# Matmul order in the split-precision projection loop, and the step at which deferred transposed writes are emitted

A Trainium2 kernel in Tile, reviewed for correctness before it was run.

## The reference

~~~python
import math
import jax, jax.numpy as jnp
from jax import lax
import numpy as np
D_MODEL = 2048
BATCH = 1
SEQ = 256
DEPTH = 1
RNN_WIDTH = D_MODEL
RNN_BLOCKS = 16
RNN_BLOCK = RNN_WIDTH // RNN_BLOCKS
CONV_WIDTH = 4
RG_C = 8.0
HEAD_DIM = 128
ATTN_HEADS = D_MODEL // HEAD_DIM
KV_HEADS = 4
GROUPS = ATTN_HEADS // KV_HEADS
Q_WIDTH = ATTN_HEADS * HEAD_DIM
KV_WIDTH = KV_HEADS * HEAD_DIM
IDX_HEADS = 16
IDX_DIM = 64
IDX_Q_WIDTH = IDX_HEADS * IDX_DIM
TOPK_MAX = 256
Q_BLOCK = 128
NUM_BUCKETS = 32
MAX_DISTANCE = 128
D_FF = 5504
RMS_EPS = 1e-6
IN_SPLITS = (RNN_WIDTH, RNN_WIDTH, Q_WIDTH, KV_WIDTH, KV_WIDTH, IDX_Q_WIDTH, IDX_DIM, IDX_HEADS, D_MODEL, D_MODEL)
N_IN = 2 * RNN_WIDTH + Q_WIDTH + 2 * KV_WIDTH + IDX_Q_WIDTH + IDX_DIM + IDX_HEADS + 2 * D_MODEL
kernel_name = "hybrid_rglru_dsa_macaron"
def rms_norm(x, g):
    xf = x.astype(jnp.float32)
    y = xf * lax.rsqrt(jnp.mean(xf * xf, axis=-1, keepdims=True) + RMS_EPS)
    return (y * g.astype(jnp.float32)).astype(x.dtype)
def swiglu(x, w_gate, w_up, w_down):
    return (jax.nn.silu(x @ w_gate) * (x @ w_up)) @ w_down
def causal_depthwise_conv(x, w, b):
    s = x.shape[1]
    xp = jnp.pad(x, ((0, 0), (CONV_WIDTH - 1, 0), (0, 0)))
    y = b
    for k in range(CONV_WIDTH):
        y = y + xp[:, k:k + s] * w[k]
    return y
def rg_lru(x, w_a, b_a, w_x, b_x, lam):
    bsz, s, w = x.shape
    xb = x.reshape(bsz, s, RNN_BLOCKS, RNN_BLOCK)
    r = jax.nn.sigmoid(jnp.einsum('bsnc,ncd->bsnd', xb, w_a).reshape(bsz, s, w) + b_a).astype(jnp.float32)
    i = jax.nn.sigmoid(jnp.einsum('bsnc,ncd->bsnd', xb, w_x).reshape(bsz, s, w) + b_x).astype(jnp.float32)
    log_a = -RG_C * r * jax.nn.softplus(-lam.astype(jnp.float32))
    a = jnp.exp(log_a)
    mult = jnp.sqrt(-jnp.expm1(2.0 * log_a))
    u = mult * (i * x.astype(jnp.float32))
    def combine(left, right):
        a_l, b_l = left
        a_r, b_r = right
        return a_l * a_r, a_r * b_l + b_r
    _, h = lax.associative_scan(combine, (a, u), axis=1)
    return h.astype(x.dtype)
def t5_causal_bucket(rel):
    n = jnp.maximum(rel, 0)
    max_exact = NUM_BUCKETS // 2
    nf = jnp.maximum(n, 1).astype(jnp.float32)
    large = max_exact + (jnp.log(nf / max_exact) / math.log(MAX_DISTANCE / max_exact)
                         * (NUM_BUCKETS - max_exact)).astype(jnp.int32)
    large = jnp.minimum(large, NUM_BUCKETS - 1)
    return jnp.where(n < max_exact, n, large)
def dsa_attention(q, k, v, iq, ik, iw, rel_bias):
    bsz, s, _ = q.shape
    k_top = min(TOPK_MAX, s // 4)
    nb = s // Q_BLOCK
    k = k.reshape(bsz, s, KV_HEADS, HEAD_DIM)
    v = v.reshape(bsz, s, KV_HEADS, HEAD_DIM)
    q_blk = jnp.moveaxis(q.reshape(bsz, nb, Q_BLOCK, KV_HEADS, GROUPS, HEAD_DIM), 1, 0)
    iq_blk = jnp.moveaxis(iq.reshape(bsz, nb, Q_BLOCK, IDX_HEADS, IDX_DIM), 1, 0)
    iw_blk = jnp.moveaxis((iw * (IDX_HEADS ** -0.5)).reshape(bsz, nb, Q_BLOCK, IDX_HEADS), 1, 0)
    pos_blk = jnp.arange(s, dtype=jnp.int32).reshape(nb, Q_BLOCK)
    key_pos = jnp.arange(s, dtype=jnp.int32)
    scale = HEAD_DIM ** -0.5
    idx_scale = IDX_DIM ** -0.5
    def block_fn(args):
        qb, iqb, iwb, pos = args
        dots = jnp.einsum('bqhd,bsd->bqhs', iqb, ik).astype(jnp.float32) * idx_scale
        scores = jnp.einsum('bqhs,bqh->bqs', jax.nn.relu(dots), iwb.astype(jnp.float32))
        causal = key_pos[None, None, :] <= pos[None, :, None]
        scores = jnp.where(causal, scores, -jnp.inf)
        _, idx = lax.top_k(scores, k_top)
        kg = jax.vmap(lambda kb, ib: kb[ib])(k, idx)
        vg = jax.vmap(lambda vb, ib: vb[ib])(v, idx)
        logits = jnp.einsum('bqhgd,bqshd->bqhgs', qb, kg).astype(jnp.float32) * scale
        rel = pos[None, :, None] - idx
        bias = rel_bias[t5_causal_bucket(rel)].astype(jnp.float32)
        bias = jnp.transpose(bias.reshape(bsz, Q_BLOCK, k_top, KV_HEADS, GROUPS), (0, 1, 3, 4, 2))
        valid = (rel >= 0)[:, :, None, None, :]
        logits = jnp.where(valid, logits + bias, jnp.finfo(jnp.float32).min)
        p = jax.nn.softmax(logits, axis=-1).astype(vg.dtype)
        out = jnp.einsum('bqhgs,bqshd->bqhgd', p, vg)
        return out.reshape(bsz, Q_BLOCK, Q_WIDTH)
    outs = lax.map(block_fn, (q_blk, iq_blk, iw_blk, pos_blk))
    return jnp.moveaxis(outs, 0, 1).reshape(bsz, s, Q_WIDTH)
def hybrid_mixer(h, w_in, conv_w, conv_b, rg_w_a, rg_b_a, rg_w_x, rg_b_x, rg_lambda,
                 rel_bias, w_proj_rnn, w_proj_attn, w_out):
    proj = h @ w_in
    split_pts = [int(p) for p in np.cumsum(IN_SPLITS)[:-1]]
    rx, rgate, q, k, v, iq, ik, iw, g_rnn, g_attn = jnp.split(proj, split_pts, axis=-1)
    xc = causal_depthwise_conv(rx, conv_w, conv_b)
    y_rnn = rg_lru(xc, rg_w_a, rg_b_a, rg_w_x, rg_b_x, rg_lambda) * jax.nn.gelu(rgate)
    y_attn = dsa_attention(q, k, v, iq, ik, iw, rel_bias)
    merged = (jax.nn.sigmoid(g_rnn) * (y_rnn @ w_proj_rnn)
              + jax.nn.sigmoid(g_attn) * (y_attn @ w_proj_attn))
    return merged @ w_out
def setup_inputs(seed: int = 0) -> dict:
    key = jax.random.key(seed)
    ks = jax.random.split(key, 24)
    f32 = jnp.float32
    def nrm(k, shape, fan_in):
        return jax.random.normal(k, shape, f32) * (fan_in ** -0.5)
    def gain(k, shape):
        return 1.0 + 0.02 * jax.random.normal(k, shape, f32)
    u = jax.random.uniform(ks[13], (DEPTH, RNN_WIDTH), f32, 0.9, 0.999)
    a_base = u ** (1.0 / RG_C)
    rg_lambda = jnp.log(a_base) - jnp.log1p(-a_base)
    return {
        "x": jax.random.normal(ks[0], (BATCH, SEQ, D_MODEL), f32),
        "ffn1_norm": gain(ks[1], (DEPTH, D_MODEL)),
        "ffn1_w_gate": nrm(ks[2], (DEPTH, D_MODEL, D_FF), D_MODEL),
        "ffn1_w_up": nrm(ks[3], (DEPTH, D_MODEL, D_FF), D_MODEL),
        "ffn1_w_down": nrm(ks[4], (DEPTH, D_FF, D_MODEL), D_FF),
        "mix_norm": gain(ks[5], (DEPTH, D_MODEL)),
        "w_in": nrm(ks[6], (DEPTH, D_MODEL, N_IN), D_MODEL),
        "conv_w": nrm(ks[7], (DEPTH, CONV_WIDTH, RNN_WIDTH), CONV_WIDTH),
        "conv_b": 0.01 * jax.random.normal(ks[8], (DEPTH, RNN_WIDTH), f32),
        "rg_w_a": nrm(ks[9], (DEPTH, RNN_BLOCKS, RNN_BLOCK, RNN_BLOCK), RNN_BLOCK),
        "rg_b_a": 0.01 * jax.random.normal(ks[10], (DEPTH, RNN_WIDTH), f32),
        "rg_w_x": nrm(ks[11], (DEPTH, RNN_BLOCKS, RNN_BLOCK, RNN_BLOCK), RNN_BLOCK),
        "rg_b_x": 0.01 * jax.random.normal(ks[12], (DEPTH, RNN_WIDTH), f32),
        "rg_lambda": rg_lambda,
        "rel_bias": 0.5 * jax.random.normal(ks[14], (NUM_BUCKETS, ATTN_HEADS), f32),
        "w_proj_rnn": nrm(ks[15], (DEPTH, RNN_WIDTH, D_MODEL), RNN_WIDTH),
        "w_proj_attn": nrm(ks[16], (DEPTH, Q_WIDTH, D_MODEL), Q_WIDTH),
        "w_out": nrm(ks[17], (DEPTH, D_MODEL, D_MODEL), D_MODEL),
        "ffn2_norm": gain(ks[18], (DEPTH, D_MODEL)),
        "ffn2_w_gate": nrm(ks[19], (DEPTH, D_MODEL, D_FF), D_MODEL),
        "ffn2_w_up": nrm(ks[20], (DEPTH, D_MODEL, D_FF), D_MODEL),
        "ffn2_w_down": nrm(ks[21], (DEPTH, D_FF, D_MODEL), D_FF),
        "final_norm": gain(ks[22], (D_MODEL,)),
    }
def reference(x, ffn1_norm, ffn1_w_gate, ffn1_w_up, ffn1_w_down, mix_norm, w_in, conv_w, conv_b,
              rg_w_a, rg_b_a, rg_w_x, rg_b_x, rg_lambda, rel_bias, w_proj_rnn, w_proj_attn, w_out,
              ffn2_norm, ffn2_w_gate, ffn2_w_up, ffn2_w_down, final_norm):
    for l in range(DEPTH):
        x = x + 0.5 * swiglu(rms_norm(x, ffn1_norm[l]), ffn1_w_gate[l], ffn1_w_up[l], ffn1_w_down[l])
        x = x + hybrid_mixer(rms_norm(x, mix_norm[l]), w_in[l], conv_w[l], conv_b[l],
                             rg_w_a[l], rg_b_a[l], rg_w_x[l], rg_b_x[l], rg_lambda[l],
                             rel_bias, w_proj_rnn[l], w_proj_attn[l], w_out[l])
        x = x + 0.5 * swiglu(rms_norm(x, ffn2_norm[l]), ffn2_w_gate[l], ffn2_w_up[l], ffn2_w_down[l])
    return rms_norm(x, final_norm)
_drawn_inputs = setup_inputs
def setup_inputs(seed=0):
    import zlib
    import numpy as np
    out = dict(_drawn_inputs(seed))
    spreads = {}
    factors = {'ffn1_norm': 4.319,
     'mix_norm': 3.5,
     'conv_b': 4.41,
     'rg_b_a': 58.002,
     'rg_b_x': 47.651,
     'ffn2_norm': 7.378,
     'final_norm': 8.006}
    for name, (base, spread) in spreads.items():
        noise = np.random.default_rng([zlib.crc32(name.encode()), seed]).standard_normal(out[name].shape)
        drawn = base * np.exp(spread * noise) if base else spread * noise
        out[name] = __import__('jax').numpy.asarray(drawn.astype(out[name].dtype))
    for name, factor in factors.items():
        out[name] = (out[name] * factor).astype(out[name].dtype)
    return out
~~~

## The kernel before

This version passed the check below.

~~~python
import itertools
import math
from contextlib import ExitStack
import numpy as np
import concourse.bass as bass
import concourse.tile as tile
from concourse import mybir
from concourse._compat import with_exitstack
F32 = mybir.dt.float32
F32R = mybir.dt.float32r
U16 = mybir.dt.uint16
AF = mybir.ActivationFunctionType
ALU = mybir.AluOpType
PSUM = bass.MemoryType.PSUM
DRAM = bass.MemoryType.DRAM
P = 128
D = 2048
S = 256
KT = D // P
DFF = 5504
NF = DFF // P
HEADS = 16
KVH = 4
GROUP = HEADS // KVH
IDXH = 16
TOPK = 64
CONV = 4
NBUCKET = 32
MAXDIST = 128
EPS = 1e-6
SCALE = P ** -0.5
IDX_SCALE = (IDXH ** -0.5) * (64 ** -0.5)
G = 8
T2 = 9
SOON = 7
AFTER = 11
IDLE = 8
BIG = 1e30
LOWEST = -3.0e38
C = 4 * P
NC = D // C
KW = (80 + KVH * P) // 2
WHOLE = DFF // C * C
TAKEN = -3.4e38
@with_exitstack
def hybrid_layer(ctx: ExitStack, tc: tile.TileContext, a, out):
    nc = tc.nc
    V, A, T, GP = nc.vector, nc.scalar, nc.tensor, nc.gpsimd
    const = ctx.enter_context(tc.tile_pool(name="const", bufs=1))
    hlp = ctx.enter_context(tc.tile_pool(name="hlp", bufs=4))
    big = ctx.enter_context(tc.tile_pool(name="big", bufs=1))
    wraw = ctx.enter_context(tc.tile_pool(name="wraw", bufs=3))
    wsp = ctx.enter_context(tc.tile_pool(name="wsp", bufs=3))
    tmp = ctx.enter_context(tc.tile_pool(name="tmp", bufs=2))
    dram = ctx.enter_context(tc.tile_pool(name="dram", bufs=1, space=DRAM))
    mm = ctx.enter_context(tc.tile_pool(name="mm", bufs=5, space=PSUM))
    aux = ctx.enter_context(tc.tile_pool(name="aux", bufs=3, space=PSUM))
    def t2(name, width=2 * S):
        return tmp.tile([P, 2 * S], F32, name=name, tag="t2", bufs=T2)[:, :width]
    def split(hi, lo, src, scale=None):
        if scale is None:
            A.activation(hi, src, AF.Copy)
            V.tensor_tensor(lo, src, hi.bitcast(F32), op=ALU.subtract)
        else:
            A.activation(hi, src, AF.Copy, scale=scale)
            V.scalar_tensor_tensor(lo, src, scale, hi.bitcast(F32), op0=ALU.mult, op1=ALU.subtract)
    class Stream:
        def __init__(self, src, width=P, rest=None):
            self.ahead, self.left = [], []
            self.loads = [(src, i, width) for i in range(src.shape[0])]
            if rest is not None:
                self.loads += [(rest, i, rest.shape[2] // 2) for i in range(rest.shape[0])]
        def load(self, parts=1, queues=None):
            src, at, width = self.loads.pop(0)
            raw = wraw.tile([P, G * P], F32, name="raw")
            n = src.shape[2] // parts
            for i in range(parts):
                (queues[i] if queues else nc.sync).dma_start(raw[:, i * n:(i + 1) * n], src[at, :, i * n:(i + 1) * n])
            self.ahead.append((raw, n, parts, width))
        def pop(self):
            if not self.left:
                if not self.ahead:
                    self.load()
                raw, n, parts, width = self.ahead.pop(0)
                hi = wsp.tile([P, G * P], F32R, name="whi")
                lo = wsp.tile([P, G * P], F32R, name="wlo")
                for i in range(0, parts * n, n):
                    split(hi[:, i:i + n], lo[:, i:i + n], raw[:, i:i + n])
                self.left = [(hi[:, i:i + width], lo[:, i:i + width]) for i in range(0, parts * n, width)]
            return self.left.pop(0)
    def psum():
        return mm.tile([P, 2 * S], F32, name="mm")
    soon, later = [], []
    def settle(todo):
        while todo:
            todo.pop(0)()
    def wide(ps, w, k0, k1, kts, xs, apart=0):
        def half(t, k, hi, lo):
            x, o = xs(k), ps[t][:, :hi.shape[1]]
            xh, xl = x[:, t * P:(t + 1) * P], x[:, S + t * P:S + (t + 1) * P]
            T.matmul(o, xh, hi, start=(k == 0), stop=False)
            T.matmul(o, xh, lo, start=False, stop=False)
            T.matmul(o, xl, hi, start=False, stop=(k == kts - 1))
        for k in range(k0, k1 - apart):
            parts = w.pop()
            for t in range(2):
                half(t, k, *parts)
            if k == SOON:
                settle(soon)
            if k == AFTER:
                settle(later)
        rest = [(k, w.pop()) for k in range(k1 - apart, k1)]
        for t in range(2):
            for k, parts in rest:
                half(t, k, *parts)
    def chunk(w, kts, xs, apart=0, each=None, ps=None):
        ps = (psum(), psum()) if ps is None else ps
        step = kts if each is None else 4
        for k in range(0, kts, step):
            wide(ps, w, k, k + step, kts, xs, apart if k + step == kts else 0)
            if each is not None:
                each()
        return ps
    def crossed(src, dst=None, tiles=4, into=None):
        n = tiles * P
        planes = []
        for t in range(2):
            pl = t2("pl").bitcast(U16)[:, :2 * n]
            V.tensor_copy(pl.rearrange("p (h c) -> p h c", h=2), src(t).bitcast(U16).rearrange("p (c h) -> p h c", h=2))
            tr = t2("tr").bitcast(U16)[:, :2 * n]
            nc.sync.dma_start(tr.rearrange("p (b s) -> p b s", s=P), pl, transpose=True)
            planes.append(tr)
        def words():
            for t, tr in enumerate(planes):
                w = t2("ht", n).rearrange("p (i s) -> p i s", s=P) if into is None else into(t)
                V.tensor_copy(w.bitcast(U16).rearrange("p i (s h) -> p i s h", h=2),
                              tr.rearrange("p (h i s) -> p i s h", h=2, s=P))
                if dst is not None:
                    dst(t, w)
        later.append(words)
    def turned(src, dst, tiles=4):
        for i in range(0, tiles, 2):
            n = min(2, tiles - i)
            pt = aux.tile([P, 2 * S], F32, name="aux")
            for j in range(n):
                for t in range(2):
                    T.transpose(pt[:, j * S + t * P:j * S + (t + 1) * P], src(t, i + j), ident)
            dst(i, n, pt.rearrange("p (j s) -> p j s", j=2)[:, :n, :])
    def whole(hl):
        return lambda k: hl[:, k, :]
    def held(ps):
        z = tmp.tile([P, 1], F32, name="zero")
        V.tensor_scalar(z, ps[:, :1], 0.0, 0.0, op0=ALU.is_gt, op1=ALU.mult)
        return z
    class Norm:
        def __init__(self, name):
            self.name = name + "r"
            self.parts = const.tile([P, NC, 2], F32, name=name)
        def add(self, t, c, x):
            A.activation(t2("sq"), x, AF.Square, accum_out=self.parts[:, c, t:t + 1])
        def sums(self):
            n = const.tile([P, 6], F32, name=self.name)
            v, s, r = n[:, 0:2], n[:, 2:4], n[:, 4:6]
            q = self.parts
            V.tensor_tensor(q[:, 0:2, :], q[:, 0:2, :], q[:, 2:4, :], op=ALU.add)
            V.tensor_tensor(v, q[:, 0, :], q[:, 1, :], op=ALU.add)
            V.tensor_scalar(v, v, 1.0 / D, EPS, op0=ALU.mult, op1=ALU.add)
            self.r = self.root(v, s, r)
        def most(self):
            q = self.parts
            V.tensor_tensor(q[:, 0, :], q[:, 0, :], q[:, 1, :], op=ALU.add)
            V.scalar_tensor_tensor(q[:, 0, :], q[:, 0, :], D * EPS, q[:, 2, :], op0=ALU.add, op1=ALU.add)
            A.activation(q[:, 1, :], q[:, 0, :], AF.Sqrt)
        def rest(self, t):
            n = tmp.tile([P, 4], F32, name="nr")
            v, s, r = n[:, 0:1], n[:, 1:2], n[:, 2:3]
            q = self.parts
            V.tensor_scalar(v, q[:, NC - 1, t:t + 1], q[:, 0, t:t + 1], 1.0 / D, op0=ALU.add, op1=ALU.mult)
            return self.root(v, s, r)
        def root(self, v, s, r):
            A.activation(s, v, AF.Sqrt)
            V.reciprocal(r, s)
            V.tensor_tensor(s, r, r, op=ALU.mult)
            V.scalar_tensor_tensor(s, s, -0.5, v, op0=ALU.mult, op1=ALU.mult)
            V.scalar_tensor_tensor(r, s, 1.5, r, op0=ALU.add, op1=ALU.mult)
            return r
    def hl_tile(name, dtype=F32R, shape=(P, KT, 2 * S)):
        return hlp.tile(list(shape), dtype, name=name, tag="hl")
    ones = const.tile([P, P], F32, name="ones")
    GP.memset(ones, 1.0)
    warm = const.tile([P, 1], F32, name="warm")
    A.activation(warm, ones[:, :1], AF.Copy)
    idle = aux.tile([P, 2 * S], F32, name="aux")
    for _ in range(IDLE):
        T.matmul(idle[:, :P], ones, ones, start=True, stop=True)
    vecs = const.tile([P, 7, KT], F32, name="vecs")
    G1, GM, G2, CB, BA, BX, LAM = (vecs[:, i, :] for i in range(7))
    def ffn(wg, wu, wd, xhl, norm, finish, opening=None, early=None):
        hs = []
        xs = whole(xhl)
        for j in range(0, NF, 4):
            if j % KT == 0:
                hs.append(hl_tile("h"))
            if j == 0:
                pg, pu = (psum(), psum()), (psum(), psum())
                for k in range(0, KT, 2):
                    if opening is not None:
                        opening(k)
                    wide(pg, wg, k, k + 2, KT, xs)
                    wide(pu, wu, k, k + 2, KT, xs)
                first = lambda pg=pg, pu=pu: hidden(0, 4, pg, pu, wu, xs, norm, hs[0])
                if opening is None:
                    norm.sums()
                    first()
                continue
            if j == 4 and opening is not None:
                pg = chunk(wg, KT, xs, each=opened(first), ps=(psum(), aux.tile([P, 2 * S], F32, name="aux")))
            else:
                pg = chunk(wg, KT, xs)
            hidden(j, min(4, NF - j), pg, None, wu, xs, norm, hs[-1])
            if early is not None and j in (4, 8):
                early(j, pg[0])
        for c in range(NC):
            finish(c, chunk(wd, NF, lambda k: hs[k // KT][:, k % KT, :], 4 * (c == NC - 1)))
    def hidden(j, tiles, pg, pu, wu, xs, norm, hl):
        n = tiles * P
        h = [t2("h"), t2("h")]
        for t in range(2):
            A.activation(h[t][:, :n], pg[t][:, :n], AF.Silu, scale=norm.r[:, t:t + 1])
        if pu is None:
            pu = chunk(wu, KT, xs)
        for t in range(2):
            V.scalar_tensor_tensor(h[t][:, :n], pu[t][:, :n], norm.r[:, t:t + 1], h[t][:, :n],
                                   op0=ALU.mult, op1=ALU.mult)
        def parts(t, w):
            o = hl[:, j % KT:j % KT + tiles, :]
            split(o[:, :, t * P:(t + 1) * P], o[:, :, S + t * P:S + (t + 1) * P], w)
        crossed(lambda t: h[t][:, :n], parts, tiles)
    def spread(hl, c, t, gains):
        split(hl[:, c, :S], hl[:, c, S:], t, scale=gains[:, c:c + 1])
    def feed(hl, c, x, gains):
        def half(t, w):
            for i in range(4):
                n = 4 * c + i
                split(hl[:, n, t * P:(t + 1) * P], hl[:, n, S + t * P:S + (t + 1) * P], w[:, i, :],
                      scale=gains[:, n:n + 1])
        def both(i, n, pt):
            for j in range(n):
                spread(hl, 4 * c + i + j, pt[:, j, :], gains)
        if c < NC - 1:
            crossed(x, half)
        else:
            soon.append(lambda: turned(lambda t, i: x(t)[:, i * P:(i + 1) * P], both))
    WG1, WU1 = Stream(a["wg1"], C, a["wg1b"]), Stream(a["wu1"], C, a["wu1b"])
    WD1 = Stream(a["wd1"], C)
    xr = hl_tile("xr", F32, (P, 32, S))
    xt = big.tile([P, 2, D], F32, name="xt", tag="f16")
    def load_x(k):
        nc.sync.dma_start(xr[:, k:k + 2, :], a["x"][:, k:k + 2, :])
    for k in range(2):
        nc.sync.dma_start(xr[:, k, :], a["x"][:, k, :])
    A.dma_start(G1, a["vecs"][:, 0, :])
    WG1.load(2, (A, A))
    WU1.load(2)
    load_x(2)
    WG1.load()
    ident = const.tile([P, P], F32, name="ident")
    cw = const.tile([P, KT, CONV], F32, name="cw")
    CM = const.tile([P, S], F32, name="CM")
    rb = const.tile([NBUCKET, HEADS], F32, name="rb")
    n1 = Norm("n1")
    x1hl = hl_tile("x1hl")
    def opening1(k):
        if k == 0:
            hi = x1hl[:, 0, :S]
            V.tensor_scalar(hi, xr[:, 0, :], G1[:, :1], None, op0=ALU.mult)
            V.scalar_tensor_tensor(x1hl[:, 0, S:], xr[:, 0, :], G1[:, :1], hi.bitcast(F32),
                                   op0=ALU.mult, op1=ALU.subtract)
            parts = WG1.pop()
            WG1.left.insert(0, parts)
        for c in range(max(k, 1), k + 2):
            spread(x1hl, c, xr[:, c, :], G1)
        if k + 4 < KT:
            load_x(k + 4)
    def rows1(c):
        cs = slice(c * C, (c + 1) * C)
        nc.sync.dma_start(xt[:, :, cs], a["x_rows"][:, :, cs])
    def squares1(c):
        for t in range(2):
            n1.add(t, c, xt[:, t, c * C:(c + 1) * C])
    def opened(hidden):
        nc.sync.dma_start(vecs[:, 1:, :], a["vecs"][:, 1:, :])
        nc.sync.dma_start(ident, a["ident"])
        nc.sync.dma_start(rb, a["rel_bias"])
        rows1(0)
        def half():
            rows1(2)
            rows1(3)
            squares1(0)
        def most():
            nc.sync.dma_start(cw, a["conv_w"])
            nc.sync.dma_start(CM, a["causal"])
            squares1(1)
            squares1(2)
        def full():
            squares1(3)
            n1.sums()
            hidden()
        rows1(1)
        steps = [half, most, full, lambda: None]
        return lambda: steps.pop(0)()
    n2 = Norm("n2")
    x1d = dram.tile([NC, 2, P, C], F32, name="x1d")
    x2hl = None
    def finish1(c, ps):
        nonlocal x2hl
        if c == 0:
            x2hl = hl_tile("x2hl")
        xn = [t2("xn"), t2("xn")]
        for t in range(2):
            V.scalar_tensor_tensor(xn[t], ps[t], 0.5, xt[:, t, c * C:(c + 1) * C], op0=ALU.mult, op1=ALU.add)
            n2.add(t, c, xn[t])
            nc.gpsimd.dma_start(x1d[c, t], xn[t])
        feed(x2hl, c, lambda t: xn[t], GM)
    hb = const.tile([P, 4, KT], F32, name="hb")
    SP2, SN4 = hb[:, 2, :], hb[:, 3, :]
    toep = dram.tile([HEADS, 3 * P], F32, name="toep")
    bk = None
    def prepare(j, after):
        nonlocal bk
        if j == 8:
            pu = aux.tile([P, 2 * S], F32, name="aux")
            T.matmul(pu[:HEADS, :3 * P], rb, bk[:NBUCKET], start=True, stop=True)
            u = t2("u", 3 * P)
            V.tensor_copy(u[:HEADS], pu[:HEADS, :3 * P])
            nc.scalar.dma_start(toep, u[:HEADS])
            return
        bk = t2("bk", 3 * P)
        nc.gpsimd.dma_start(bk[:NBUCKET], a["buckets"])
        z = held(after)
        st = const.tile([P, 6, KT], F32, name="st")
        neg, e, q_, s_, s2, ac = (st[:, i, :] for i in range(6))
        V.tensor_scalar(neg, LAM, -1.0, z, op0=ALU.mult, op1=ALU.add)
        V.tensor_tensor(e, LAM, neg, op=ALU.max)
        A.activation(e, e, AF.Tanh, scale=1.0 / 16.0)
        V.tensor_scalar(q_, e, 1.0, None, op0=ALU.add)
        V.reciprocal(q_, q_)
        V.tensor_scalar(e, e, -1.0, 1.0, op0=ALU.mult, op1=ALU.add)
        V.tensor_tensor(e, e, q_, op=ALU.mult)
        for _ in range(3):
            V.tensor_tensor(e, e, e, op=ALU.mult)
        V.tensor_scalar(q_, e, 2.0, None, op0=ALU.add)
        V.reciprocal(q_, q_)
        V.tensor_tensor(s_, e, q_, op=ALU.mult)
        V.tensor_tensor(s2, s_, s_, op=ALU.mult)
        V.tensor_scalar(ac, s2, 1.0 / 19.0, None, op0=ALU.mult)
        for k in range(17, 1, -2):
            V.scalar_tensor_tensor(ac, ac, 1.0 / k, s2, op0=ALU.add, op1=ALU.mult)
        V.scalar_tensor_tensor(ac, ac, 1.0, s_, op0=ALU.add, op1=ALU.mult)
        V.tensor_scalar(neg, neg, 0.0, 2.0, op0=ALU.max, op1=ALU.mult)
        V.scalar_tensor_tensor(SP2, ac, 4.0, neg, op0=ALU.mult, op1=ALU.add)
        V.tensor_scalar(SN4, SP2, -2.0, None, op0=ALU.mult)
        V.tensor_scalar(hb[:, 0, :], BA, 0.5, z, op0=ALU.mult, op1=ALU.add)
        V.tensor_scalar(hb[:, 1, :], BX, 0.5, z, op0=ALU.mult, op1=ALU.add)
    ffn(WG1, WU1, WD1, x1hl, n1, finish1, opening=opening1, early=prepare)
    xs2 = whole(x2hl)
    misc = hl_tile("misc", F32, (P, 32, S))
    qT = hl_tile("qT", F32, (P, 32, S))
    yat = hl_tile("yat")
    Q = qT[:, :KT, :]
    TB = qT[:, KT:, :]
    IQ = misc[:, 0:8, :]
    K = misc[:, 8:12, :]
    SCORE, TOP = misc[:, 12, :], [misc[:, 13, :], misc[:, 14, :]]
    VT = misc[:, 16:20, :].rearrange("p a b -> p (a b)").rearrange("p (t v) -> p t v", t=2)
    VS = misc[:, 16:20, :].rearrange("p a b -> p (a b)").rearrange("p (t g d) -> p t g d", t=2, g=KVH)
    IK = misc[:, 20, :]
    pT = misc[:, 21:27, :].rearrange("p a b -> p (a b)").rearrange("p (b h q) -> p b h q", b=3, h=GROUP)
    RL = misc[:, 21:27, :].rearrange("p (i k) s -> p i k s", k=2)
    LT = misc[:, 0:8, :].rearrange("p (i k) s -> p i (k s)", k=2)
    MK = misc[:, 27:29, :].rearrange("p a b -> p (a b)")
    CN = misc[:, 30, :]
    SC = misc[:, 31, :]
    r2 = None
    def scaled(ps, t, n=C, func=AF.Copy):
        x = t2("x", n)
        A.activation(x, ps[t][:, :n], func, scale=r2[:, t:t + 1])
        return x
    def across(ps, tile, i, func=AF.Copy):
        x = [scaled(ps, t, func=func) for t in range(2)]
        crossed(lambda t: x[t], into=lambda t: tile[:, i:i + 4, t * P:(t + 1) * P])
    tasks = []
    def work(n):
        for _ in range(min(n, len(tasks))):
            tasks.pop(0)()
    def paced(*counts):
        left = list(counts)
        return lambda: work(left.pop(0))
    def biases(i):
        rows = toep[2 * i:2 * i + 2]
        nc.sync.dma_start(TB[:, 2 * i:2 * i + 2, :],
                          bass.AP(tensor=rows.tensor, offset=rows.offset + 1,
                                  ap=[[1, P], list(rows.ap[0]), [1, S]]))
    tasks += [lambda i=i: biases(i) for i in range(8)]
    W = Stream(a["w_iq"], C)
    for c in range(2):
        ps = chunk(W, KT, xs2, each=paced(1, 1, 1, 1))
        if c == 0:
            n2.sums()
            r2 = n2.r
            rh = const.tile([P, 2], F32, name="rh")
            V.tensor_scalar(rh, r2, 0.5, None, op0=ALU.mult)
            rq = const.tile([P, 2], F32, name="rq")
            V.tensor_scalar(rq, r2, SCALE, None, op0=ALU.mult)
        across(ps, IQ, 4 * c)
    W = Stream(a["w_ik"], KW)
    IW = const.tile([P, 32], F32, name="IW")
    kx = [t2("kx"), t2("kx")]
    ps = chunk(W, KT, xs2)
    for t in range(2):
        r = r2[:, t:t + 1]
        V.tensor_scalar(IW[:, t * 16:(t + 1) * 16], ps[t][:, 64:80], r, IDX_SCALE, op0=ALU.mult, op1=ALU.mult)
        ik = t2("ik", P)
        for i in range(2):
            A.activation(ik[:, i * 64:(i + 1) * 64], ps[t][:, :64], AF.Copy, scale=r)
        A.activation(kx[t][:, :KW - 80], ps[t][:, 80:KW], AF.Copy, scale=r)
        def key(t=t, ik=ik):
            pt = aux.tile([P, 2 * S], F32, name="aux")
            T.transpose(pt[:, :P], ik, ident)
            A.activation(IK[:, t * P:(t + 1) * P], pt[:, :P], AF.Copy)
        tasks.append(key)
    V.tensor_scalar(CN, CM, -1.0, -LOWEST, op0=ALU.add, op1=ALU.mult)
    def indexer(qt):
        n = P * (qt + 1)
        acc = SC[:, :n]
        for t in range(0, 8, 2):
            pair = []
            for par in range(2):
                ps = aux.tile([P, 2 * S], F32, name="aux")
                for k in range(2):
                    rows = slice(64 * par, 64 * par + 64)
                    T.matmul(ps[:, k * S:k * S + n], IQ[rows, t + k, qt * P:(qt + 1) * P], IK[rows, :n],
                             start=True, stop=True)
                rl = RL[:, (t + par) % 3]
                A.activation(rl[:, :, :n], ps.rearrange("p (k s) -> p k s", k=2)[:, :, :n], AF.Relu)
                pair.append(rl)
            for h in range(4):
                head = 2 * t + h
                w = IW[:, qt * 16 + head:qt * 16 + head + 1]
                rl = pair[h % 2][:, h // 2, :n]
                if head == 0:
                    V.tensor_scalar(acc, rl, w, None, op0=ALU.mult)
                else:
                    V.scalar_tensor_tensor(acc, rl, w, acc, op0=ALU.mult, op1=ALU.add)
            yield
        c = CM[:, S - n:]
        sc = SCORE
        V.tensor_tensor(sc[:, :n], acc, c, op=ALU.mult)
        V.tensor_tensor(sc[:, :n], sc[:, :n], CN[:, S - n:], op=ALU.add)
        cur = sc
        for i in range(TOPK // 8):
            m8 = tmp.tile([P, 8], F32, name="m8")
            V.max(m8, cur[:, :n])
            nxt = TOP[i % 2]
            V.match_replace(nxt[:, :n], m8, cur[:, :n], TAKEN)
            cur = nxt
            if i % 2:
                yield
        m = MK[:, qt * P:qt * P + n]
        V.tensor_tensor(m, cur[:, :n], sc[:, :n], op=ALU.not_equal)
        V.tensor_tensor(m, m, c, op=ALU.mult)
        V.tensor_scalar(m, m, -1.0, BIG, op0=ALU.add, op1=ALU.mult)
        yield
    steps = itertools.chain(indexer(0), indexer(1))
    tasks += [lambda: next(steps, None) for _ in range(18)]
    ps = chunk(W, KT, xs2, each=paced(2, 1, 1, 1))
    for t in range(2):
        A.activation(kx[t][:, KW - 80:], ps[t][:, :KW], AF.Copy, scale=r2[:, t:t + 1])
    crossed(lambda t: kx[t], into=lambda t: K[:, :, t * P:(t + 1) * P])
    pv = chunk(Stream(a["w_v"], C), KT, xs2, each=paced(2, 2, 2, 2))
    for t in range(2):
        A.activation(VT[:, t, :], pv[t], AF.Copy, scale=r2[:, t:t + 1])
    halves = ((0, slice(0, P)), (1, slice(P, P + S)))
    def back(row):
        n = row.shape[1]
        return bass.AP(tensor=row.tensor, offset=row.offset + n - 1, ap=[list(row.ap[0]), [-1, n]])
    def logits(h):
        g = h // GROUP
        ps = aux.tile([P, 2 * S], F32, name="aux")
        T.matmul(ps[:, :P], Q[:, h, :P], K[:, g, :P], start=True, stop=True)
        T.matmul(ps[:, P:P + S], Q[:, h, P:], K[:, g, :], start=True, stop=True)
        tm = LT[:, h % 2, :P + S]
        GP.tensor_tensor(tm[:, :P], back(TB[:, h, :P]), MK[:, :P], op=ALU.add)
        GP.tensor_tensor(tm[:, P:], back(TB[:, h, :]), MK[:, P:P + S], op=ALU.add)
        lg = LT[:, 2 + h % 2, :P + S]
        sm = tmp.tile([P, 8], F32, name="sm")
        for qt, sl in halves:
            V.tensor_tensor_reduce(lg[:, sl], ps[:, sl], tm[:, sl], scale=1.0, scalar=TAKEN,
                                   op0=ALU.add, op1=ALU.max, accum_out=sm[:, qt:qt + 1])
        V.tensor_scalar(sm[:, 2:4], sm[:, 0:2], -1.0, None, op0=ALU.mult)
        for qt, sl in halves:
            A.activation(lg[:, sl], lg[:, sl], AF.Exp, bias=sm[:, 2 + qt:3 + qt],
                         accum_out=sm[:, 4 + qt:5 + qt])
        V.reciprocal(sm[:, 6:8], sm[:, 4:6])
        for qt, sl in halves:
            V.tensor_scalar(lg[:, sl], lg[:, sl], sm[:, 6 + qt:7 + qt], None, op0=ALU.mult)
        return lg
    def transposed(h, lg):
        pt = aux.tile([P, 2 * S], F32, name="aux")
        for b in range(3):
            T.transpose(pt[:, b * P:(b + 1) * P], lg[:, b * P:(b + 1) * P], ident)
        A.activation(pT[:, :, h % GROUP, :], pt[:, :3 * P].rearrange("p (b q) -> p b q", b=3), AF.Copy)
    def values(g):
        for qt in range(2):
            po = aux.tile([P, 2 * S], F32, name="aux")
            if qt == 0:
                T.matmul(po, VS[:, 0, g, :], pT[:, 0], start=True, stop=True)
            else:
                T.matmul(po, VS[:, 0, g, :], pT[:, 1], start=True, stop=False)
                T.matmul(po, VS[:, 1, g, :], pT[:, 2], start=False, stop=True)
            pv = po.rearrange("p (h q) -> p h q", h=GROUP)
            hs = slice(g * GROUP, (g + 1) * GROUP)
            split(yat[:, hs, qt * P:(qt + 1) * P], yat[:, hs, S + qt * P:S + (qt + 1) * P], pv)
    def attention():
        before = None
        for h in range(HEADS + 1):
            lg = logits(h) if h < HEADS else None
            if h:
                transposed(h - 1, before)
                if h % GROUP == 0:
                    values(h // GROUP - 1)
            before = lg
            yield
    attend = attention()
    tasks += [lambda: next(attend) for _ in range(HEADS + 1)]
    W = Stream(a["w_q"], C)
    for c, pace in enumerate(((2, 2, 2, 0), (0, 0, 2, 1), (1, 1, 1, 1), (1, 1, 1, 1))):
        ps = chunk(W, KT, xs2, each=paced(*pace))
        x = [t2("x"), t2("x")]
        for t in range(2):
            A.activation(x[t], ps[t], AF.Copy, scale=rq[:, t:t + 1])
        crossed(lambda t, x=x: x[t], into=lambda t, c=c: Q[:, 4 * c:4 * c + 4, t * P:(t + 1) * P])
    def gate(ps, t):
        g = t2("gt")
        A.activation(g, ps[t], AF.Tanh, scale=rh[:, t:t + 1])
        return g
    gad = dram.tile([NC, 2, P, C], F32, name="gad")
    mad = dram.tile([NC, 2, P, C], F32, name="mad")
    WGA, WPA = Stream(a["w_ga"], C), Stream(a["w_pa"], C)
    W = Stream(a["w_rx"], C)
    rgt = TAU = XI = None
    hst = big.tile([P, KT, S], F32, name="hst", tag="f16")
    was = {}
    def conv(n):
        was[n] = wa = tmp.tile([P, 2, P], F32, name="wa", bufs=3)
        nc.sync.dma_start(wa[:, 0, :], a["rg_w_a"][n])
        nc.sync.dma_start(wa[:, 1, :], a["rg_w_x"][n])
        x, xc = TAU[:, n, :], XI[:, n, :]
        A.activation(xc, x, AF.Identity, scale=cw[:, n, CONV - 1:CONV], bias=CB[:, n:n + 1])
        for k in range(1, CONV):
            V.scalar_tensor_tensor(xc[:, k:], x[:, :S - k], cw[:, n, CONV - 1 - k:CONV - k], xc[:, k:],
                                   op0=ALU.mult, op1=ALU.add)
    def gates(n):
        wa = was.pop(n)
        t, y, xi = TAU[:, n, :], hst[:, n, :], XI[:, n, :]
        pg = aux.tile([P, 2 * S], F32, name="aux")
        T.matmul(pg[:, :S], wa[:, 0, :], xi, start=True, stop=True)
        T.matmul(pg[:, S:], wa[:, 1, :], xi, start=True, stop=True)
        ta = t2("ta").rearrange("p (k s) -> p k s", k=2)
        for k in range(2):
            A.activation(ta[:, k, :], pg[:, k * S:(k + 1) * S], AF.Tanh, scale=0.5, bias=hb[:, k, n:n + 1])
        A.activation(t, ta[:, 0, :], AF.Tanh, scale=SP2[:, n:n + 1], bias=SP2[:, n:n + 1])
        A.activation(y, ta[:, 0, :], AF.Exp, scale=SN4[:, n:n + 1], bias=SN4[:, n:n + 1])
        A.activation(y, y, AF.Copy, scale=0.5, bias=0.5)
        V.scalar_tensor_tensor(xi, ta[:, 1, :], 1.0, xi, op0=ALU.add, op1=ALU.mult)
        q = t2("q", S)
        V.scalar_tensor_tensor(q, t, 1.0, y, op0=ALU.add, op1=ALU.mult)
        V.scalar_tensor_tensor(y, q, 2.0, y, op0=ALU.subtract, op1=ALU.mult)
    scanned = 0
    def scan(n):
        nonlocal scanned
        z = held(known)
        if n % 4 == 0:
            A.activation(TAU[:, n:n + 4, :], TAU[:, n:n + 4, :], AF.Sqrt, bias=z)
        t, y, xi = TAU[:, n, :], hst[:, n, :], XI[:, n, :]
        V.scalar_tensor_tensor(xi, xi, z, t, op0=ALU.add, op1=ALU.mult)
        V.scalar_tensor_tensor(xi, y, -1.0, xi, op0=ALU.mult, op1=ALU.mult)
        GP.tensor_scalar(t, y, -2.0, -1.0, op0=ALU.mult, op1=ALU.add)
        V.tensor_tensor_scan(y, t, xi, 0.0, op0=ALU.mult, op1=ALU.add)
        scanned = n + 1
    for j in range(NC):
        ps = chunk(W, KT, xs2, each=paced(1, 1, 1, 1))
        if j == 0:
            x = [scaled(ps, t) for t in range(2)]
            def into(t):
                nonlocal rgt, TAU, XI
                if rgt is None:
                    rgt = hl_tile("rgt", F32, (P, 32, S))
                    TAU, XI = rgt[:, :KT, :], rgt[:, KT:, :]
                return TAU[:, :4, t * P:(t + 1) * P]
            crossed(lambda t, x=x: x[t], into=into)
        else:
            across(ps, TAU, 4 * j)
        ga = chunk(WGA, KT, xs2, each=paced(1, 2 if j == 0 else 1, *((1, 1) if j < NC - 1 else (2, 2))))
        known = ga[0]
        for t in range(2):
            nc.gpsimd.dma_start(gad[j, t], gate(ga, t))
        order = ((conv, 0), (conv, 1), (gates, 0), (conv, 2), (gates, 1), (conv, 3), (gates, 2), (gates, 3))
        tasks[len(tasks):] = [lambda f=f, n=4 * j + i: f(n) for f, i in order]
    yrn = hl_tile("yrn")
    W = Stream(a["w_rg"], C)
    tasks += [lambda n=n: scan(n) for n in range(KT)]
    for j in range(NC):
        ps = chunk(W, KT, xs2, each=paced(2, 2, 2, 2) if j == 0 else paced(1, 1, 1, 1))
        known = ps[0]
        g = [scaled(ps, t, func=AF.Gelu_apprx_tanh) for t in range(2)]
        def half(t, w, j=j):
            while scanned < 4 * j + 4:
                work(1)
            V.tensor_tensor(w, w, hst[:, 4 * j:4 * j + 4, t * P:(t + 1) * P], op=ALU.mult)
            o = yrn[:, 4 * j:4 * j + 4, :]
            split(o[:, :, t * P:(t + 1) * P], o[:, :, S + t * P:S + (t + 1) * P], w)
        crossed(lambda t, g=g: g[t], half)
        ga = [t2("ga"), t2("ga")]
        for t in range(2):
            nc.gpsimd.dma_start(ga[t], gad[j, t])
        pa = chunk(WPA, KT, whole(yat), each=paced(1, 1, 1, 1))
        known = pa[0]
        for t in range(2):
            V.scalar_tensor_tensor(ga[t], ga[t], 1.0, pa[t], op0=ALU.add, op1=ALU.mult)
            nc.gpsimd.dma_start(mad[j, t], ga[t])
    W, W2 = Stream(a["w_gr"], C), Stream(a["w_pr"], C)
    mg = hl_tile("mg")
    def merge(j):
        ma = [t2("ma"), t2("ma")]
        for t in range(2):
            nc.gpsimd.dma_start(ma[t], mad[j, t])
        pg = chunk(W, KT, xs2)
        m = [gate(pg, t) for t in range(2)]
        pr = chunk(W2, KT, whole(yrn), 4 * (j == NC - 1))
        for t in range(2):
            V.scalar_tensor_tensor(m[t], m[t], 1.0, pr[t], op0=ALU.add, op1=ALU.mult)
            V.tensor_tensor(m[t], m[t], ma[t], op=ALU.add)
        def half(t, w):
            o = mg[:, 4 * j:4 * j + 4, :]
            split(o[:, :, t * P:(t + 1) * P], o[:, :, S + t * P:S + (t + 1) * P], w)
        def both(i, n, pt):
            o = mg[:, 4 * j + i:4 * j + i + n, :]
            split(o[:, :, :S], o[:, :, S:], pt)
        if j < NC - 1:
            crossed(lambda t: m[t], half)
        else:
            soon.append(lambda: turned(lambda t, i: m[t][:, i * P:(i + 1) * P], both))
    for j in range(NC):
        merge(j)
    n3 = Norm("n3")
    W = Stream(a["w_out"], C)
    x3hl = hl_tile("x3hl")
    x2t = big.tile([P, 2, D], F32, name="x2t", tag="f16")
    def combine(c):
        old = [t2("xo"), t2("xo")]
        for t in range(2):
            GP.dma_start(old[t], x1d[c, t])
        ps = chunk(W, KT, whole(mg), 4 * (c == NC - 1))
        for t in range(2):
            new = x2t[:, t, c * C:(c + 1) * C]
            V.scalar_tensor_tensor(new, ps[t], 0.5, old[t], op0=ALU.mult, op1=ALU.add)
            n3.add(t, c, new)
        feed(x3hl, c, lambda t: x2t[:, t, c * C:(c + 1) * C], G2)
    for c in range(NC):
        combine(c)
    n4 = Norm("n4")
    gfb = None
    def finish2(c, ps):
        nonlocal gfb
        if c == 0:
            gfb = hl_tile("gfb", F32, (P, 32, S)).rearrange("p a b -> p (a b)")[:, :D]
            nc.sync.dma_start(gfb, bass.AP(tensor=a["gains"].tensor, offset=a["gains"].offset, ap=[[0, P], [1, D]]))
        cs = slice(c * C, (c + 1) * C)
        for t in range(2):
            xn = t2("xn")
            V.scalar_tensor_tensor(xn, ps[t], 0.5, x2t[:, t, cs], op0=ALU.mult, op1=ALU.add)
            n4.add(t, c, xn)
            V.tensor_tensor(x2t[:, t, cs], xn, gfb[:, cs], op=ALU.mult)
            if c == NC - 1:
                r = n4.rest(t)
                for i in range(NC):
                    o = x2t[:, t, i * C:(i + 1) * C]
                    if i == 1:
                        A.activation(o, o, AF.Copy, scale=r)
                    else:
                        V.tensor_scalar(o, o, r, None, op0=ALU.mult)
                    nc.sync.dma_start(out[t * P:(t + 1) * P, i * C:(i + 1) * C], o)
        if c == NC - 2:
            n4.most()
    ffn(Stream(a["wg2"], C, a["wg2b"]), Stream(a["wu2"], C, a["wu2b"]), Stream(a["wd2"], C), x3hl, n3, finish2)
def _buckets():
    n = np.maximum(np.arange(3 * P) - P, 0)
    exact = NBUCKET // 2
    nf = np.maximum(n, 1).astype(np.float32)
    large = exact + (np.log(nf / exact) / math.log(MAXDIST / exact) * (NBUCKET - exact)).astype(np.int32)
    b = np.where(n < exact, n, np.minimum(large, NBUCKET - 1))
    return (np.arange(NBUCKET)[:, None] == b[None, :]).astype(np.float32)
def _rows(w):
    k, n = w.shape
    c = min(C, n)
    t = np.asarray(w).reshape(k // P, P, n // c, c).transpose(2, 0, 1, 3).reshape(-1, 2, P, c)
    return np.ascontiguousarray(t.transpose(0, 2, 1, 3)).reshape(-1, P, 2 * c)
def _cols(v):
    return np.asarray(v).reshape(KT, P).T
def kernel(**inputs):
    import concourse.bacc as bacc
    from concourse.bass_utils import run_bass_kernel_spmd
    i = {k: np.asarray(v) for k, v in inputs.items()}
    w_in = i["w_in"][0]
    lay = {
        "x": np.ascontiguousarray(i["x"][0].T.reshape(KT, P, S).transpose(1, 0, 2)),
        "vecs": np.ascontiguousarray(np.stack(
            [_cols(i[n]) for n in ("ffn1_norm", "mix_norm", "ffn2_norm", "conv_b",
                                   "rg_b_a", "rg_b_x", "rg_lambda")], axis=1)),
        "x_rows": np.ascontiguousarray(i["x"][0].reshape(2, P, D).transpose(1, 0, 2)),
        "gains": np.ascontiguousarray(i["final_norm"]).reshape(1, D),
        "conv_w": np.ascontiguousarray(i["conv_w"][0].reshape(CONV, KT, P).transpose(2, 1, 0)),
        "rg_w_a": np.ascontiguousarray(i["rg_w_a"][0]),
        "rg_w_x": np.ascontiguousarray(i["rg_w_x"][0]),
        "rel_bias": np.ascontiguousarray(i["rel_bias"]),
        "wg1": _rows(i["ffn1_w_gate"][0][:, :WHOLE]),
        "wg1b": _rows(i["ffn1_w_gate"][0][:, WHOLE:]),
        "wu1": _rows(i["ffn1_w_up"][0][:, :WHOLE]),
        "wu1b": _rows(i["ffn1_w_up"][0][:, WHOLE:]),
        "wd1": _rows(i["ffn1_w_down"][0]),
        "w_rx": _rows(w_in[:, :2048]),
        "w_rg": _rows(w_in[:, 2048:4096]),
        "w_q": _rows(w_in[:, 4096:6144]),
        "w_ik": np.concatenate([_rows(m) for m in np.split(
            np.concatenate([w_in[:, 8192:8272], w_in[:, 6144:6656]], axis=1), 2, axis=1)]),
        "w_v": _rows(w_in[:, 6656:7168]),
        "w_iq": _rows(w_in[:, 7168:8192]),
        "w_gr": _rows(w_in[:, 8272:10320]),
        "w_ga": _rows(w_in[:, 10320:]),
        "w_pr": _rows(i["w_proj_rnn"][0]),
        "w_pa": _rows(i["w_proj_attn"][0]),
        "w_out": _rows(i["w_out"][0]),
        "wg2": _rows(i["ffn2_w_gate"][0][:, :WHOLE]),
        "wg2b": _rows(i["ffn2_w_gate"][0][:, WHOLE:]),
        "wu2": _rows(i["ffn2_w_up"][0][:, :WHOLE]),
        "wu2b": _rows(i["ffn2_w_up"][0][:, WHOLE:]),
        "wd2": _rows(i["ffn2_w_down"][0]),
        "ident": np.eye(P, dtype=np.float32),
        "buckets": _buckets(),
        "causal": (np.arange(S)[None, :] <= P + np.arange(P)[:, None]).astype(np.float32),
    }
    nc = bacc.Bacc("TRN2", target_bir_lowering=False, num_devices=1)
    arrays, args = {}, {}
    for name, v in lay.items():
        arrays[f"in_{name}"] = v
        args[name] = nc.dram_tensor(f"in_{name}", v.shape, mybir.dt.from_np(v.dtype), kind="ExternalInput").ap()
    o = nc.dram_tensor("out_y", (S, D), F32, kind="ExternalOutput").ap()
    with tile.TileContext(nc) as tc:
        hybrid_layer(tc, args, o)
    got = run_bass_kernel_spmd(nc, [arrays], core_ids=[0]).results[0]["out_y"]
    return np.asarray(got).reshape(1, S, D)
~~~

## The change

The three partial products of each weight step are regrouped so that both token halves first consume the high weight part (`xh*hi`, `xl*hi`) and only then the low part (`xh*lo`). This gives the vector engine longer to produce `lo` before the tensor engine needs it. The deferred unpacking of transposed blocks is also moved later: to step 23 of the 43-step down projections, and to step 14 in the recurrent and attention-merge phase. There the transpose DMA and the queued recurrence tasks get more time before their results are needed.

~~~diff
--- before.py
+++ after.py
@@ -33,8 +33,9 @@
 G = 8
 T2 = 9
 SOON = 7
 AFTER = 11
+LATE = 23
 IDLE = 8
 BIG = 1e30
 LOWEST = -3.0e38
 C = 4 * P
@@ -89,26 +90,29 @@
                 self.left = [(hi[:, i:i + width], lo[:, i:i + width]) for i in range(0, parts * n, width)]
             return self.left.pop(0)
     def psum():
         return mm.tile([P, 2 * S], F32, name="mm")
-    soon, later = [], []
+    soon, later, at = [], [], [AFTER]
     def settle(todo):
         while todo:
             todo.pop(0)()
     def wide(ps, w, k0, k1, kts, xs, apart=0):
-        def half(t, k, hi, lo):
+        def half(t, k, hi, lo, low=None):
             x, o = xs(k), ps[t][:, :hi.shape[1]]
             xh, xl = x[:, t * P:(t + 1) * P], x[:, S + t * P:S + (t + 1) * P]
-            T.matmul(o, xh, hi, start=(k == 0), stop=False)
-            T.matmul(o, xh, lo, start=False, stop=False)
-            T.matmul(o, xl, hi, start=False, stop=(k == kts - 1))
+            if low != 1:
+                T.matmul(o, xh, hi, start=(k == 0), stop=False)
+                T.matmul(o, xl, hi, start=False, stop=False)
+            if low != 0:
+                T.matmul(o, xh, lo, start=False, stop=(k == kts - 1))
         for k in range(k0, k1 - apart):
-            parts = w.pop()
-            for t in range(2):
-                half(t, k, *parts)
+            hi, lo = w.pop()
+            for low in range(2):
+                for t in range(2):
+                    half(t, k, hi, lo, low=low)
             if k == SOON:
                 settle(soon)
-            if k == AFTER:
+            if k == (at[0] if kts == KT else LATE):
                 settle(later)
         rest = [(k, w.pop()) for k in range(k1 - apart, k1)]
         for t in range(2):
             for k, parts in rest:
@@ -600,8 +604,9 @@
                 return TAU[:, :4, t * P:(t + 1) * P]
             crossed(lambda t, x=x: x[t], into=into)
         else:
             across(ps, TAU, 4 * j)
+        at[0] = AFTER + 3
         ga = chunk(WGA, KT, xs2, each=paced(1, 2 if j == 0 else 1, *((1, 1) if j < NC - 1 else (2, 2))))
         known = ga[0]
         for t in range(2):
             nc.gpsimd.dma_start(gad[j, t], gate(ga, t))
@@ -628,8 +633,9 @@
         known = pa[0]
         for t in range(2):
             V.scalar_tensor_tensor(ga[t], ga[t], 1.0, pa[t], op0=ALU.add, op1=ALU.mult)
             nc.gpsimd.dma_start(mad[j, t], ga[t])
+    at[0] = AFTER
     W, W2 = Stream(a["w_gr"], C), Stream(a["w_pr"], C)
     mg = hl_tile("mg")
     def merge(j):
         ma = [t2("ma"), t2("ma")]
~~~

## The check

The check is the build for the chip, then a run in the instruction-level simulator with its race detector on. The run must end, and the outputs must be finite and agree with the reference within bounds. The ways it can end:

A. it passes
B. a data race: two accesses to the same memory (SBUF, PSUM or DRAM) that nothing orders, a PSUM bank conflict among them
C. a semaphore race: a wait that different increments can meet, or an increment or clear that is not ordered with a wait and can change what the wait sees
D. deadlock or hang: instructions wait on each other for ever, whether the build finds the cycle, the simulator stops, or the run times out
E. NaN or inf turns up in an output or on the way
F. wrong values: finite, but they differ from the reference by more than the check allows
G. a read of memory that was never written or still holds another tile's data, or an access out of bounds
H. the build refuses the kernel: no space, an operand or instruction that the hardware rules do not allow, or a check of the builder such as low-precision accumulation
I. the chip stops the program with an error

## The review, before the run

**PSUM accumulation order.** The new `half` issues `xh*hi` with `start=(k == 0)`, then `xl*hi`, and in the second pass `xh*lo` with `stop=(k == kts - 1)`. The start is still the first write into each bank. `ps[0]` and `ps[1]` are separate bank-sized tiles, so the start for `t=1` cannot clear the bits of `t=0`. The Trainium skill ("PSUM — Partial Sum Buffer") limits that clear to the one bank being written. In the `rest` path `low` is None, so both `if` bodies run and each k still gets exactly three products, the last carrying the stop. Each product appears once.

**Is `later` always emptied?** With `apart=4` and `kts=16` the plain loop covers k 0..11. Such chunks occur only in `merge(3)` and `combine(3)`, after `at[0] = AFTER` restores 11, so 11 is reached. With `kts=43` and `apart=4` it covers 0..38, and 23 is reached. While `at[0]` is 14, every chunk uses `each` with no `apart`, so the last `wide` (12..15) hits 14.

**Down projection at LATE.** The last hidden block (j=40, three tiles) writes `hs[2][:, 8:11]`, which the chunk reads at k=40..42. Step 23 is traced earlier, so the read follows the write. `x2hl` columns 0..11 are written inside down chunks 1..3 at step 23. Columns 12..15 come from `soon` at step 7 of the first `w_iq` chunk, before k=12 reads them.

**Tasks that could overtake the later settle.** This place deserves the least trust.
- After the `w_q` chunks, 7 attention steps remain (heads 10..15 and the tail). The first `w_rx` chunk runs heads 10..13. The last `Q` block settles there at k=11, because `at[0]` changes only after that chunk. Head 12 runs at the third `each`, which is after it.
- The `ga` chunk of j=0 runs `paced(1, 2, 1, 1)`, which finishes attention by k=8. `rgt` is then created in `into` at k=14, when `qT` and `misc` have had their last traced access. Its slot can be freed.
- `conv` and `gates` of group j are appended after `ga` of j. That chunk has already written `TAU` for the group at k=14, so `TAU` is neither None nor unwritten.
- Groups 0..2 drain in the following 4+4 tasks. Group 3 drains in the eight tasks of the first `w_rg` chunk, leaving only scans.
- In the first `pa` chunk scans 0, 1 and 2 now run by pace. At k=14 `while scanned < 4 * j + 4` forces scan 3 before `hst` is read. Later trips are ahead (13 scans after j=1), and the loop guards them anyway.

**t2 slots (9).** During a `ga` chunk the two `tr` tiles stay live while `gates` uses `ta` and `q`. Those words write `TAU` directly and need no `ht`. In `w_rg` the live set is two `tr`, two `ga` and two `ht`, which is six. No t2 tile is allocated between `crossed` and step 23 of a down chunk. No cycle appears.

**Other slots.** The first-write order of the `hl` tiles is unchanged: `x2hl`, `qT`, `misc`, `yat`, `rgt`, `yrn`, `mg`, `x3hl`. Each finds a slot whose earlier tile has its last access traced before. `known` adds at most one extra bank to the four of two open chunks, within `mm` bufs=5. `whi` and `wlo` keep three buffers and the same pop order.

**Names and shapes.** `at` inside `Stream.load` is a method local and does not shadow the list that `wide` reads. No shape or dtype changes.

**Numerics.** The same three products are summed in another order, so only fp32 rounding differs. A borderline top-64 choice could flip, but that exposure existed before.

Chances: A 93%, B 1%, C 0.5%, D 2%, E 0.5%, F 1.5%, G 1%, H 0.4%, I 0.1%.

Forecast: A

## The result

The version passed the check.

## An earlier try

An earlier version of this change read memory that it had not written, or went out of bounds:

~~~text
RuntimeError: Attempt to read data for sbuf tensor x3hl_11561 (id: 1994) accessed memory that's potentially conflicting with
  - yat_5368 (line 192, id: 946)
~~~

From that version to this one:

~~~diff
--- before.py
+++ after.py
@@ -634,6 +634,7 @@
         for t in range(2):
             V.scalar_tensor_tensor(ga[t], ga[t], 1.0, pa[t], op0=ALU.add, op1=ALU.mult)
             nc.gpsimd.dma_start(mad[j, t], ga[t])
+    at[0] = AFTER
     W, W2 = Stream(a["w_gr"], C), Stream(a["w_pr"], C)
     mg = hl_tile("mg")
     def merge(j):
~~~

## Which parts matter

Each of these was run through the same check:

- the change without its part at lines 98 to 110 (from `def half(t, k, hi, lo):`) of the kernel before: passed the check

## Why

The build orders two conflicting accesses in the order in which the code traces them. The deferred closures in `later` therefore have to be run, at trace time, before any matmul that reads what they write. The change moves that moment, so each batch of queued closures must meet two conditions. The settle step must lie inside the plain loop `range(k0, k1 - apart)` of a chunk traced after the batch is queued, and it must come before the first read of the blocks being written.

**The reset to 11, decided by the earlier try.** That try lacked the line `at[0] = AFTER` before the merge phase, so the value stayed `AFTER + 3`, which is 14. The last `combine` calls `chunk(W, KT, whole(mg), 4 * (c == NC - 1))`, whose plain loop for c=3 covers k 0..11. Step 14 falls into the `rest` path, which has no settle.

The words for x3hl blocks 8..11, queued by `feed` in `combine(2)`, then stayed in `later`. The second feed-forward started, and the `wide` calls of its first block read `x3hl` at k=8..11 while the settle waited for k=14. Those blocks had not been written and still held yat's data, which is what the message names: `x3hl` against `yat`.

Blocks 12..15 were not at risk, because `soon` settles at k=7. `merge(3)` has the same `apart` chunk, but its preceding `pg` chunk has no `apart` and had already emptied `later`. With the reset, `combine(3)` settles at k=11, the last step of its plain loop.

**LATE = 23.** Down projections have 43 steps, or 0..38 in the plain loop when `apart` is 4, so 23 is always reached. The last hidden block (j=40, three tiles) is read at k=40..42, after the settle. A value of 39 or more would be skipped in the last chunk, leaving x2hl blocks 8..11 unwritten when the next projection reads them at k=8 (not run).

**Step 14 while it is in force.** Every chunk in that stretch has 16 steps and no `apart`, so 14 is reached. The paced tasks could still overtake a later settle. The last Q block settles at k=11 of the first `w_rx` chunk, because `at[0]` changes only after that chunk; head 12 runs in the third `each`, after it. `conv` tasks are queued after the `ga` chunk that writes their `TAU` group. The closure for the gated product catches up with `while scanned < 4 * j + 4`.

**Matmul order.** `start=(k == 0)` stays on the first product into each bank and `stop=(k == kts - 1)` on the last, and the two halves use separate bank-sized tiles. The Trainium skill's page "PSUM — Partial Sum Buffer" confines the start's clear to the bank written, so interleaving the halves is safe. Had the start been left on a later product, that product would on a chip have overwritten the earlier sums (not run).

**What the evidence leaves open.** The run without lines 98 to 110 decides little. That range ends at `if k == AFTER:`, so it removes the settle condition together with the matmul order, and what remains of the change has no reader. No run separates LATE, the move to 14 and the matmul order. How much slack each has is counted from the code, not measured.

## On a chip

The simulator pass shows nothing about whether the extra time for `lo` and for the transposed blocks shortens the kernel; no timing is shown. The new summation order fits the start rule of the skill's PSUM page, but no chip run is shown.

## The review in hindsight

The review was right, and its deciding step was to compare the settle step with the plain loop of each `apart` chunk: "Such chunks occur only in `merge(3)` and `combine(3)`, after `at[0] = AFTER` restores 11, so 11 is reached." The earlier try, which differs from this version only in lacking that line, failed.

One real weakness is the ranking. The review gave the least trust to tasks overtaking the settle, while the `apart` interaction is where the earlier try had failed. It did not work out what a missed settle would cost: x3hl blocks 8..11 read at k=8 of the next feed-forward. Its LATE check was sound and used the same range, 0..38.

## What to carry to other kernels

When deferred writes are emitted at a chosen loop step, list every loop that can hold the step, including variants whose tail runs in a separate path, and check that the step lies inside the part that tests it. Then find the first later read of each deferred block and check that it is traced after that step. If the step is a mutable setting, check where it is put back before a loop of a different shape begins. When a run leaves a part out, read which lines went with it: if the rest of the change has no effect, the run repeats the old version.
